# A change to a kernel

A Trainium2 kernel in Tile. Each change is traced through the code before it is run; then its result is given, and at the end why.

## The inputs

From the reference program:

~~~python
D_MODEL = 1024
BATCH = 1
SEQ = 512
DEPTH = 2
SB_HEADS = 4
SB_HEAD_DIM = 128
SB_WIDTH = SB_HEADS * SB_HEAD_DIM
SB_BLOCK = 128
SSM_D_INNER = 3 * D_MODEL // 2
SSM_HEAD_DIM = 64
SSM_HEADS = SSM_D_INNER // SSM_HEAD_DIM
SSM_GROUPS = 8
SSM_STATE = 128
SSM_CONV = 4
SSM_CHUNK = 128
SSM_CONV_DIM = SSM_D_INNER + 2 * SSM_GROUPS * SSM_STATE
FFN_HIDDEN = 2816
NORM_EPS = 1e-6
DT_MIN = 1e-3
DT_MAX = 1e-1
IN_WIDTH = 3 * SB_WIDTH + SSM_D_INNER + SSM_CONV_DIM + SSM_HEADS + 2 * D_MODEL
IN_SPLITS = (
    SB_WIDTH,
    2 * SB_WIDTH,
    3 * SB_WIDTH,
    3 * SB_WIDTH + SSM_D_INNER,
    3 * SB_WIDTH + SSM_D_INNER + SSM_CONV_DIM,
    3 * SB_WIDTH + SSM_D_INNER + SSM_CONV_DIM + SSM_HEADS,
    3 * SB_WIDTH + SSM_D_INNER + SSM_CONV_DIM + SSM_HEADS + D_MODEL,
)
kernel_name = "hybrid_stickbreaking_mamba2_macaron"
_drawn_inputs = setup_inputs
def setup_inputs(seed: int = 0) -> dict:
    key = jax.random.key(seed)
    ks = jax.random.split(key, 24)
    def dense(k, shape, fan_in):
        return jax.random.normal(k, shape, jnp.float32) * (fan_in ** -0.5)
    def gain(k, width):
        return 1.0 + 0.02 * jax.random.normal(k, (DEPTH, width), jnp.float32)
    dt = jnp.exp(jax.random.uniform(ks[8], (DEPTH, SSM_HEADS), jnp.float32,
                                    minval=math.log(DT_MIN), maxval=math.log(DT_MAX)))
    dt_bias = dt + jnp.log(-jnp.expm1(-dt))
    a_log = jnp.log(jax.random.uniform(ks[9], (DEPTH, SSM_HEADS), jnp.float32, minval=1.0, maxval=16.0))
    return {
        "x": jax.random.normal(ks[0], (BATCH, SEQ, D_MODEL), jnp.float32),
        "ffn1_norm": gain(ks[1], D_MODEL),
        "ffn1_w_up": dense(ks[2], (DEPTH, D_MODEL, 2 * FFN_HIDDEN), D_MODEL),
        "ffn1_w_down": dense(ks[3], (DEPTH, FFN_HIDDEN, D_MODEL), FFN_HIDDEN),
        "mix_norm": gain(ks[4], D_MODEL),
        "w_in": dense(ks[5], (DEPTH, D_MODEL, IN_WIDTH), D_MODEL),
        "conv_w": dense(ks[6], (DEPTH, SSM_CONV, SSM_CONV_DIM), SSM_CONV),
        "conv_b": 0.02 * jax.random.normal(ks[7], (DEPTH, SSM_CONV_DIM), jnp.float32),
        "dt_bias": dt_bias,
        "a_log": a_log,
        "d_skip": 1.0 + 0.02 * jax.random.normal(ks[10], (DEPTH, SSM_HEADS), jnp.float32),
        "ssm_norm": gain(ks[11], SSM_D_INNER),
        "w_branch_sb": dense(ks[12], (DEPTH, SB_WIDTH, D_MODEL), SB_WIDTH),
        "w_branch_ssm": dense(ks[13], (DEPTH, SSM_D_INNER, D_MODEL), SSM_D_INNER),
        "w_out": dense(ks[14], (DEPTH, D_MODEL, D_MODEL), D_MODEL),
        "ffn2_norm": gain(ks[15], D_MODEL),
        "ffn2_w_up": dense(ks[16], (DEPTH, D_MODEL, 2 * FFN_HIDDEN), D_MODEL),
        "ffn2_w_down": dense(ks[17], (DEPTH, FFN_HIDDEN, D_MODEL), FFN_HIDDEN),
        "final_norm": 1.0 + 0.02 * jax.random.normal(ks[18], (D_MODEL,), jnp.float32),
    }
def setup_inputs(seed=0):
    import zlib
    import numpy as np
    out = dict(_drawn_inputs(seed))
    spreads = {}
    factors = {'ffn1_norm': 4.034,
     'conv_b': 2.958,
     'd_skip': 7.104,
     'ssm_norm': 4.299,
     'ffn2_norm': 5.583,
     'final_norm': 2.906}
    for name, (base, spread) in spreads.items():
        noise = np.random.default_rng([zlib.crc32(name.encode()), seed]).standard_normal(out[name].shape)
        drawn = base * np.exp(spread * noise) if base else spread * noise
        out[name] = __import__('jax').numpy.asarray(drawn.astype(out[name].dtype))
    for name, factor in factors.items():
        out[name] = (out[name] * factor).astype(out[name].dtype)
    return out
~~~

## The kernel

This version passes the check below. Parts that the changes do not touch are left out, as marked.

~~~python
from contextlib import ExitStack
from functools import partial
import concourse.bass as bass
import concourse.tile as tile
from concourse import mybir
from concourse.masks import make_identity
F32 = mybir.dt.float32
F32R = mybir.dt.float32r
I32 = mybir.dt.int32
AF = mybir.ActivationFunctionType
ALU = mybir.AluOpType
PSUM = bass.MemoryType.PSUM
DRAM = bass.MemoryType.DRAM
ENGINES = {mybir.EngineType.SP, mybir.EngineType.PE, mybir.EngineType.Activation, mybir.EngineType.DVE, mybir.EngineType.Pool}
P = 128
SEQ = 512
NT = SEQ // P
DM = 1024
KB = DM // P
DEPTH = 2
SBH = 4
SBW = SBH * P
DIN = 1536
GROUPS = 8
HPG = 3
HD = 64
GW = HPG * HD
HEADS = GROUPS * HPG
FFN = 2816
FB = FFN // P
SLICES = ((0, 8), (8, 16), (16, 22))
SEVEN = ("11", "12", "s2", "s1", "s3", "s4", "22")
STORED = ("11", "12", "s1", "22")
EPS = 1e-6
KCONV = 4
OFF_Q, OFF_K, OFF_V = 0, SBW, 2 * SBW
OFF_Z = 3 * SBW
OFF_X = OFF_Z + DIN
OFF_B = OFF_X + DIN
OFF_C = OFF_B + GROUPS * P
OFF_DT = OFF_C + GROUPS * P
OFF_GS = OFF_DT + HEADS
OFF_GM = OFF_GS + DM
G_FFN1, G_MIX, G_FFN2, G_FIN = 0, 8, 16, 24
G_SSM = 32
G_DTB = 44
G_ALOG = G_DTB + HEADS
G_D = G_ALOG + HEADS
NPAR = G_D + HEADS
EARLY = 6
MERGE_ORDER = tuple(range(EARLY, KB)) + tuple(range(EARLY))
OUT_ORDER = tuple(i // 2 + KB // 2 * (i % 2) for i in range(KB))
TAPS = KCONV + 1
NCONV = (DIN // P + 2 * GROUPS) * TAPS
# ... lines 55 to 73 left out
def conv_at(kind, i):
    if kind == "x":
        return OFF_X + i * P, i * TAPS
    at = (OFF_B, OFF_C)[kind == "c"] + i * P
    return at, (DIN // P + GROUPS * (kind == "c") + i) * TAPS
def ssm_rows():
    rows = []
    for p in range(GROUPS // 2):
        a, b = 2 * p * GW, (2 * p + 1) * GW
        rows += list(range(a, a + P)) + list(range(b, b + P))
        rows += list(range(a + P, a + GW)) + list(range(b + P, b + GW))
    return rows
def qkv_order():
    for h in range(SBH):
        yield from (("q", h), ("k", h))
        if h == SBH - 2:
            for u in range(NT):
                yield "v", u
def pairs_from(layer, f):
    return {(0, 1): 6, (1, 1): 2}.get((layer, f), 0)
def leading(layer, f):
    return [(layer, f, "pair", j, part) for j, parts in
            ((0, SEVEN[:2]), (2, SEVEN[:2]), (0, SEVEN[2:]), (2, SEVEN[2:])) for part in parts]
def unit_order(layer):
    def ffn(f):
        for s, (j0, j1) in enumerate(SLICES):
            if s == 0 and not pairs_from(layer, f):
                for key in leading(layer, f):
                    yield key, KB
                j0 = 4
            for j in range(j0, j1):
                if j < pairs_from(layer, f):
                    yield (layer, f, "gate", j), KB
                    yield (layer, f, "up", j), KB
                elif j % 2 == 0:
                    for part in SEVEN:
# ... lines 110 to 121 left out
    for m in MERGE_ORDER[:2]:
        yield (layer, "bsb", m), SBH
    for i, m in enumerate(MERGE_ORDER):
        yield (layer, "bssm", m, 0), 6
        yield (layer, "bssm", m, 1), 6
        if i + 2 < KB:
            yield (layer, "bsb", MERGE_ORDER[i + 2]), SBH
    for m in OUT_ORDER:
        yield (layer, "out", m), KB
    yield from ffn(2)
def all_units():
    table, off = {}, 0
    for layer in range(DEPTH):
        for key, n in unit_order(layer):
            table[key] = (off, n)
            if "pair" not in key or key[-1] in STORED:
                off += n * P * P
    return table, off
class Builder:
    LOOK = 2
    AHEAD = 4
    PITCH = 5
    ROOM = 3
    def __init__(self, ctx, tc, xT, wflat, par, taps, out):
# ... lines 146 to 149 left out
        self.keys = list(self.units)
        self.pos = 0
        self.raw, self.loaded = [], []
        self.count = 0
# ... lines 154 to 157 left out
        for i, key in enumerate(self.keys):
            if key[2:] == ("gate", 0):
                first = i + 4
            if key[2:] == ("pair", 0, "11"):
                first = i - 4
                for n, part in enumerate(("s2", "s1", "s3")):
                    self.early.setdefault(first + n, []).append(key[:-1] + (part,))
            elif "pair" in key and key[-2] and key[-1] in ("s1", "s3"):
                self.early.setdefault(max(first, i - (5 if key[-1] == "s1" else 4)), []).append(key)
        self.logs = True
    def name(self, s):
        self.count += 1
        return f"{s}_{self.count}"
    def t(self, pool, shape, tag, dtype=F32, bufs=None):
        return pool.tile(list(shape), dtype, tag=tag, name=self.name(tag), bufs=bufs)
    def tables(self, logs):
        if logs and not self.logs:
            self.nc.scalar.preload_act_table_set("natural_log_exp_and_others")
        self.logs = logs
    def spawn(self, gen, wait=0, first=False):
        self.side.insert(0 if first else len(self.side), [gen, wait])
    def tick(self):
        self.now += 1
        for task in list(self.side):
            task[1] -= 1
            if task[1] <= 0:
                try:
                    task[1] = next(task[0])
                except StopIteration:
                    self.side.remove(task)
    def gather(self, wait=0, group=False):
        self.burst = self.now + wait
        self.free = dict(pt=1, pa=0) if group else dict(pt=2, pa=1)
    def meet(self, tag, limit):
        while self.burst != self.now or not self.free[tag]:
            if limit <= 0 and self.burst <= self.now:
                self.gather(1)
            limit -= 1
            yield 1
        self.free[tag] -= 1
    def flush(self):
        while self.side:
            self.tick()
    def take(self, tag):
        while not self.room[tag]:
            yield 1
        self.room[tag] -= 1
        return self.t(self.mp, [P, SEQ], tag, bufs=self.ROOM)
    def give(self, *tags):
        for tag in tags:
            self.room[tag] += 1
    def stored(self, key):
        off, n = self.units[key]
        return self.wflat[off:off + n * P * P].rearrange("(p f) -> p f", p=P)
    def fetch(self, i):
        key = self.keys[i]
        raw = None
        if "pair" not in key or key[-1] in ("11", "12", "22"):
            raw = self.t(self.wraw, [P, KB * P], "wraw")
            self.nc.sync.dma_start(raw[:, :self.units[key][1] * P], self.stored(key))
            if key[-1] in ("11", "12"):
                self.sums[key] = raw
        self.raw.append(raw)
        for key in self.early.get(i, ()):
            raw = self.t(self.sx, [P, KB * P], key[-1], bufs=1 if key[-1] == "s2" else 2)
            self.nc.sync.dma_start(raw, self.stored(key[:-1] + ("s1",)))
            self.spawn(self.onto(key, raw), 9)
    def onto(self, key, raw):
        for part in {"s1": ("22",), "s3": ("11",), "s2": ("22", "11"), "s4": ("12",)}[key[-1]]:
            self.nc.gpsimd.dma_start(raw, self.stored(key[:-1] + (part,)), accum_op=ALU.add)
            if key[-1] != "s2" or part == "11":
                self.sums[key] = raw
            yield 9
    def add(self, key):
        base = key[:-1]
        if key[-1] == "s2":
            r = self.sums[key] = self.t(self.sx, [P, KB * P], "s2", bufs=1)
            a, b = self.sums[base + ("s1",)], self.sums.pop(base + ("11",))
        else:
            r = a = self.sums[base + ("s2",)]
            b = self.sums.pop(base + ("12",))
        self.nc.vector.tensor_tensor(r, a, b, op=ALU.add)
        yield 1
    def convert(self, i):
        nc = self.nc
        key = self.keys[i]
        n = self.units[key][1] * P
        raw, self.raw[i] = self.raw[i], None
        if key[-1] in ("s1", "s3"):
            raw = self.sums[key] if key[-1] == "s1" else self.sums.pop(key)
        elif key[-1] in ("s2", "s4"):
            while key[2:] == ("pair", 0, "s4") and key not in self.sums:
                yield 1
            raw = self.sums[key[:-1] + ("s2",)]
        hi = self.t(self.wsp, [P, KB * P], "whi", F32R)
        lo = self.t(self.wsp, [P, KB * P], "wlo", F32R)
        nc.scalar.copy(hi[:, :n], raw[:, :n])
        yield 2
        nc.vector.tensor_tensor(lo[:, :n], raw[:, :n], hi[:, :n].bitcast(F32), op=ALU.subtract)
        self.loaded[i] = (hi, lo)
        if key[2:] == ("pair", 0, "s2"):
            self.spawn(self.onto(key[:-1] + ("s4",), raw), 2)
    def ahead(self, look=LOOK):
        last = len(self.keys) - 1
        while len(self.loaded) <= min(self.pos + look, last):
            i = len(self.loaded)
            while len(self.raw) <= i:
                self.fetch(len(self.raw))
            self.loaded.append(None)
            self.spawn(self.convert(i), first=True)
        while len(self.raw) <= min(self.pos + self.AHEAD, last) and len(self.raw) - len(self.loaded) < 2:
            self.fetch(len(self.raw))
        for i in range(self.summed, min(self.pos + self.LOOK + 1, last) + 1):
            if self.keys[i][-1] in ("s2", "s4") and self.keys[i][-2]:
                self.spawn(self.add(self.keys[i]))
            self.summed = i + 1
    def unit(self, *key, ahead=True):
        assert self.keys[self.pos] == key, (self.keys[self.pos], key)
        if ahead:
            self.ahead()
        w = self.loaded[self.pos]
        assert w is not None, key
        self.loaded[self.pos] = None
        self.pos += 1
        return w
    def mm3(self, ps, a, b, start, stop, **kw):
        mm = self.nc.tensor.matmul
        mm(ps, a[0], b[0], start=start, stop=False, **kw)
        mm(ps, a[1], b[0], start=False, stop=False, **kw)
        mm(ps, a[0], b[1], start=False, stop=stop, **kw)
    def dense(self, ps, w, rhs, k0, k1, start=True, stop=True, each=None, base=None):
        for k in range(k0, k1):
            ks = slice((k - (k0 if base is None else base)) * P, (k - (k0 if base is None else base) + 1) * P)
            self.mm3(ps, (w[0][:, ks], w[1][:, ks]), rhs[k], start and k == k0, stop and k == k1 - 1)
            if each is not None:
                next(each, None)
            self.tick()
    def product(self, rhs, *key):
        ps = self.t(self.pmm, [P, SEQ], "mm")
        self.dense(ps, self.unit(*key), rhs, 0, self.units[key][1])
        return ps
    def project(self, *key, swap=False, aside=False):
        ps = self.t(self.pa, [P, SEQ], "pa") if aside else self.t(self.pmm, [P, SEQ], "mm")
        w, normed = self.unit(*key), self.normed
        if swap and not normed and self.scaled_blocks >= KB // 2:
            new = []
            each = self.swapped(new)
            for _ in range(len(self.hx)):
                next(each)
            self.dense(ps, w, self.h, 0, KB, each=each)
            self.h, self.normed = new, True
        else:
            self.dense(ps, w, self.h, 0, KB)
        return ps, normed
    def swapped(self, new):
        nc = self.nc
        for k in range(KB):
            hi, lo = self.hx[k] if k < len(self.hx) else self.pair(self.hp, ("hhi", "hlo"))
            new.append((hi, lo))
            nc.scalar.copy(hi, self.tt[k])
            nc.vector.tensor_tensor(lo, self.tt[k], hi.bitcast(F32), op=ALU.subtract)
            yield
    def scale_blocks(self, gain):
        while self.rs is None:
            yield 1
        for k in range(KB):
            self.nc.vector.scalar_tensor_tensor(self.tt[k], self.x[k], gain[:, k:k + 1], self.rs,
                                                op0=ALU.mult, op1=ALU.mult)
            self.scaled_blocks = k + 1
            yield 1
    def combine(self, k, gain):
        nc, half, m = self.nc, SEQ // 2, k + KB // 2
        a, b = slice(0, half), slice(half, SEQ)
        x = self.x[k]
        u, v = (self.t(self.tp, [P, SEQ], "uv", bufs=4) for _ in range(2))
        nc.scalar.activation(u[:, b], x[:, b], AF.Copy, scale=gain[:, k:k + 1])
        nc.scalar.activation(v, self.x[m], AF.Copy, scale=gain[:, m:m + 1])
        yield 2
        nc.vector.scalar_tensor_tensor(u[:, a], x[:, a], gain[:, k:k + 1], u[:, b], op0=ALU.mult, op1=ALU.subtract)
        nc.vector.tensor_tensor(u[:, b], v[:, b], u[:, b], op=ALU.subtract)
        yield 1
        nc.vector.scalar_tensor_tensor(v[:, b], u[:, a], -1.0, v[:, b], op0=ALU.mult, op1=ALU.subtract)
        nc.vector.scalar_tensor_tensor(v[:, a], v[:, b], -1.0, v[:, a], op0=ALU.mult, op1=ALU.subtract)
        gap = 1 if m == KB - 1 else 2
        yield gap
        two = []
        for t in (u, v):
            two.append(self.t(self.tp, [P, SEQ], "th", F32R, bufs=KB))
            nc.scalar.copy(two[-1], t)
            yield gap
        for i, t, hi in zip((k, m), (u, v), two):
            lo = self.t(self.tp, [P, SEQ], "tl", F32R, bufs=KB)
            nc.vector.tensor_tensor(lo, t, hi.bitcast(F32), op=ALU.subtract)
            self.diff[i] = (hi, lo)
            yield 1
    def open_norm(self, tiles, gain):
        self.tt, self.normed, self.scaled_blocks = tiles, False, 0
        self.spawn(self.scale_blocks(gain))
    def split(self, parts, src, scale=None):
        hi, lo = parts
        if scale is None:
            self.nc.scalar.copy(hi, src)
        else:
            self.nc.scalar.activation(hi, src, AF.Copy, scale=scale)
        yield 1
        if scale is None:
            self.nc.vector.tensor_tensor(lo, src, hi.bitcast(F32), op=ALU.subtract)
        else:
            self.nc.vector.scalar_tensor_tensor(lo, src, scale, hi.bitcast(F32), op0=ALU.mult, op1=ALU.subtract)
    def pair(self, pool, tags, shape=(P, SEQ)):
        return tuple(self.t(pool, shape, tag, F32R) for tag in tags)
# ... lines 369 to 371 left out
        def weights(i, cs):
            off, _ = self.units[self.keys[i]]
            src = self.wflat[off:off + KB * P * P].rearrange("(p f) -> p f", p=P)
            nc.sync.dma_start(self.raw[i][:, cs], src[:, cs])
# ... lines 376 to 381 left out
    def opening(self, gain):
# ... lines 383 to 385 left out
        for _ in raws:
            w.append((self.t(self.wsp, [P, KB * P], "whi", F32R), self.t(self.wsp, [P, KB * P], "wlo", F32R)))
        ps = [self.t(self.pa, [P, SEQ], "pa") for _ in raws]
        for k in range(KB):
# ... lines 390 to 398 left out
            for a, b in ((0, 0), (1, 0), (0, 1)):
                for p, parts in zip(ps, w):
                    nc.tensor.matmul(p, parts[a][:, ks], h[b], start=k + a + b == 0, stop=k == KB - 1 and b == 1)
            if k == KB - 1:
                self.ahead()
            self.tick()
            self.tick()
        self.tick()
        self.pos = 2
        return ps
    def consts(self):
        nc = self.nc
        c = self.cst
        self.ident = c.tile([P, P], F32, name="ident")
        make_identity(nc, self.ident)
        self.ones = c.tile([P, P], F32, name="ones")
        nc.vector.memset(self.ones, 1.0)
        small = c.tile([P, 1 + NT], F32, name="small")
# ... lines 417 to 419 left out
        self.nones = c.tile([P, P], F32R, name="nones")
        self.ntri = c.tile([P, P], F32R, name="ntri")
        with self.tc.tile_pool(name="cst_tmp", bufs=1, reuse_waits="tile") as tp:
            neg = tp.tile([P, P], F32, name="neg")
            nc.vector.memset(neg, -1.0)
            nc.vector.tensor_copy(self.nones, neg)
            tri = tp.tile([P, P], F32, name="tri")
            nc.gpsimd.affine_select(out=tri, in_=neg, pattern=[[-1, P]], compare_op=ALU.is_ge, fill=0.0,
                                    base=0, channel_multiplier=1)
            nc.vector.tensor_copy(self.ntri, tri)
        self.upto = c.tile([P, P], F32, name="upto")
        nc.gpsimd.affine_select(out=self.upto, in_=self.ones, pattern=[[1, P]], compare_op=ALU.is_ge, fill=0.0,
                                base=0, channel_multiplier=-1)
    def norm_start(self):
        self.h, self.diff = [None] * KB, [None] * KB
        self.rs = None
    def norm_split(self, m, gain):
        nc, x = self.nc, self.x[m]
        hi, lo = self.pair(self.hp, ("hhi", "hlo"))
        nc.scalar.activation(hi, x, AF.Copy, scale=gain[:, m:m + 1])
        yield 1
        nc.vector.scalar_tensor_tensor(lo, x, gain[:, m:m + 1], hi.bitcast(F32), op0=ALU.mult, op1=ALU.subtract)
        self.h[m] = (hi, lo)
    def norm_square(self, m):
        nc, x = self.nc, self.x[m]
        if m == 0:
            self.acc = self.t(self.nrm, [P, SEQ], "acc")
            nc.scalar.activation(self.acc, x, AF.Square)
            return
        sq = self.tt[m] if self.pos <= 8 else self.t(self.nrm, [P, SEQ], "sq")
        nc.scalar.activation(sq, x, AF.Square)
        yield 1
        nc.vector.tensor_tensor(self.acc, self.acc, sq, op=ALU.add)
    def norm_end(self, wait, gap=2):
# ... lines 454 to 461 left out
        for part in two:
            nc.tensor.matmul(ps, self.nones, part, start=part is two[0], stop=part is two[1])
        yield 3
        y, t = self.t(self.nrm, [P, SEQ], "rs"), self.t(self.nrm, [P, SEQ], "acc")
# ... lines 466 to 474 left out
    def scaled(self, r, ps, scale=None):
        nc = self.nc
        while self.rs is None:
            yield 1
        if scale is None:
            nc.vector.tensor_tensor(r, ps, self.rs, op=ALU.mult)
        else:
            nc.vector.scalar_tensor_tensor(r, ps, scale, self.rs, op0=ALU.mult, op1=ALU.mult)
    def gate(self, pg, g):
        nc = self.nc
        yield from self.scaled(g, pg)
        yield 3
        self.tables(False)
        nc.scalar.activation(g, g, AF.Silu)
        yield 1
        nc.vector.tensor_tensor(g, g, self.rs, op=ALU.mult)
        self.gated[g.name] = True
    def up(self, pu, g, fp, parts):
        while not self.gated.pop(g.name, False):
            yield 1
        a = self.t(fp, [P, SEQ], "a")
        self.nc.vector.tensor_tensor(a, pu, g, op=ALU.mult)
        yield 2
        yield from self.split(parts, a)
    def pair_of_blocks(self, base, fp, two):
        nc, half, n = self.nc, SEQ // 2, KB // 2
        a, b = slice(0, half), slice(half, SEQ)
        diff = self.diff
        chain, ps2 = (self.t(self.pmm, [P, SEQ], "mm") for _ in range(2))
        ps3 = self.t(self.pa, [P, SEQ], "pa")
        def product(ps, part, rhs, cols, start):
            hi, lo = self.unit(*base, part)
            for j in range(2):
                for k in range(n):
                    ks = slice((j * n + k) * P, (j * n + k + 1) * P)
                    self.mm3(ps[:, j * half:(j + 1) * half], (hi[:, ks], lo[:, ks]),
                             [r[:, cols] for r in rhs[k]], start and j + k == 0, k == n - 1, skip_group_check=True)
                    if k % 2:
                        self.tick()
        def activate(g, c, cols):
            while self.rs is None:
                yield 1
            norm(nc.gpsimd if c is up1 else nc.vector, g, cols)
            yield 4 if c is up1 else 1
            self.tables(False)
            nc.scalar.activation(g, g, AF.Silu)
            yield 1
            if c is up1:
                norm(nc.gpsimd, g, cols)
                yield 3
            while not c:
                yield 1
            r = self.t(fp, [P, SEQ], "a")
            nc.vector.scalar_tensor_tensor(r, c[0], -1.0, g, op0=ALU.mult, op1=ALU.mult)
            yield 1
            r = r.rearrange("p (j t) -> p j t", j=2)
            yield from self.split([t.rearrange("p (j t) -> p j t", j=2)[:, :, cols] for t in two], r)
        def normed_up(c):
            while self.rs is None:
                yield 1
            norm(nc.gpsimd, c, b)
            yield 3
            up2.append(c)
        def norm(eng, r, cols):
            r = r.rearrange("p (j t) -> p j t", j=2)
            eng.tensor_tensor(r, r, self.rs[:, cols].unsqueeze(1).to_broadcast([P, 2, half]), op=ALU.mult)
        up1, up2 = [], []
        g1, g2 = (self.t(fp, [P, SEQ], "g", bufs=4) for _ in range(2))
        product(chain, "11", self.h[:n], a, True)
        nc.scalar.copy(g1, chain)
        product(ps2, "12", self.h[n:], a, True)
        nc.vector.tensor_tensor(g1, g1, ps2, op=ALU.add)
        self.spawn(activate(g1, up1, a))
        yield
        while None in self.diff:
            self.tick()
        product(chain, "s2", diff[n:], b, False)
        nc.scalar.copy(g2, chain)
        product(ps3, "s1", diff[:n], a, True)
        c = self.t(fp, [P, SEQ], "c", bufs=2)
        nc.scalar.copy(c, ps3)
        product(chain, "s3", diff[:n], b, False)
        nc.vector.tensor_tensor(c, chain, c, op=ALU.add)
        self.spawn(normed_up(c))
        product(ps3, "s4", self.h[n:], b, False)
        nc.vector.tensor_tensor(g2, g2, ps3, op=ALU.add)
        self.spawn(activate(g2, up2, b))
        product(chain, "22", diff[n:], a, False)
        up1.append(chain)
    def down(self, pd, m, gain, last):
        x = self.x[m]
        self.nc.vector.scalar_tensor_tensor(x, pd, 0.5, x, op0=ALU.mult, op1=ALU.add)
        if last:
            yield from self.x_final(m, gain, 2 if self.tp is None else 3)
    def x_final(self, m, gain, gap=2):
        x = self.x[m]
        yield 1
        if gain is not None:
            yield from self.norm_split(m, gain)
            if self.tp is not None and m >= KB // 2:
                self.spawn(self.combine(m - KB // 2, gain), 2)
        else:
# ... lines 577 to 579 left out
        yield from self.norm_square(m)
        if gain is None:
            self.nc.scalar.activation(self.xg[m], x, AF.Copy, scale=self.pars[0][:, G_FIN + m:G_FIN + m + 1])
        if self.xd is not None:
            self.nc.sync.dma_start(self.xd[m], x)
        if m == KB - 1:
            yield from self.norm_end(6, gap)
    def ending(self, base, act, n, fp):
        nc, half = self.nc, SEQ // 2
        blocks, units, squares, self.closing = OUT_ORDER[-3:], {}, {}, False
        gain = self.pars[0][:, G_FIN:G_FIN + KB]
        def block(m, ps, cols):
# ... lines 592 to 595 left out
            nc.scalar.activation(sq, x, AF.Square)
            self.closing = m == KB - 1 and cols.start
            if m == KB - 1:
                squares[cols.start] = sq
# ... lines 600 to 603 left out
        def finish(cols):
            ps = self.t(self.ptr, [P, SEQ], "pt")[:, :half]
            nc.tensor.matmul(ps, self.ones, self.acc[:, cols], start=True, stop=False)
            nc.tensor.matmul(ps, self.ones, squares[cols.start], start=False, stop=True)
            y = self.t(fp, [P, SEQ], "c", bufs=2)[:, :half]
            t, v = (self.t(fp, [P, SEQ], "a")[:, :half] for _ in range(2))
# ... lines 610 to 617 left out
            for m in range(KB):
                if m == 2 and not cols.start:
                    while not self.closing:
                        yield 1
# ... lines 622 to 627 left out
                else:
                    nc.vector.tensor_tensor(r, r, y, op=ALU.mult)
                (nc.scalar if m % 2 and cols.start else nc.sync).dma_start(self.out[m][:, cols], r)
        for m in blocks:
            self.xg[m] = self.t(self.hp, [P, SEQ], "hhi", F32R).bitcast(F32)
        for h in range(2):
            cols = slice(h * half, (h + 1) * half)
            for i, m in enumerate(blocks):
                pool, tag = (self.pa, "pa") if h and i else (self.pmm, "mm")
                ps = self.t(pool, [P, SEQ], tag)[:, :half]
                if h == 0:
                    units[m] = self.unit(*base, m)
                hi, lo = units[m]
                for k in range(n):
# ... lines 642 to 654 left out
    def ffn(self, layer, f, gain, gain_next):
        tc = self.tc
        with tc.tile_pool(name=f"act{layer}{f}", bufs=8, reuse_waits="tile") as ap, \
                tc.tile_pool(name=f"ffn{layer}{f}", bufs=3, reuse_waits="tile") as fp:
            self.gated = {}
            for s, (j0, j1) in enumerate(SLICES):
                act, quads = [], []
                last = s == len(SLICES) - 1
                for j in range(j0, j1):
                    if j % 2 == 0:
                        two = self.pair(ap, ("act", "act"), (P, 2 * SEQ))
                        act += [tuple(t[:, i * SEQ:(i + 1) * SEQ] for t in two) for i in range(2)]
                    if j >= pairs_from(layer, f):
                        if j % 2 == 0:
                            quads.append(self.pair_of_blocks((layer, f, "pair", j), fp, two))
                            next(quads[-1])
                        if j % 2 == 0 and (j or pairs_from(layer, f)):
                            for quad in quads:
                                for _ in quad:
                                    pass
                            quads = []
                        continue
                    g = self.t(fp, [P, SEQ], "g", bufs=4)
                    if self.pos == 0:
                        pg, pu = self.opening(gain)
                        self.spawn(self.gate(pg, g))
                        for k in range(KB // 2):
                            self.spawn(self.combine(k, gain), 12 + 14 * k)
                    else:
                        pg = self.product(self.h, layer, f, "gate", j)
                        self.spawn(self.gate(pg, g))
                        pu = self.product(self.h, layer, f, "up", j)
                    self.spawn(self.up(pu, g, fp, act[-2 + j % 2]))
                n, both = j1 - j0, []
                for m in OUT_ORDER[:2]:
                    both.append((self.t(self.pmm, [P, SEQ], "mm"), self.unit(layer, f, "down", s, m, ahead=m == 0)))
                    self.dense(*both[-1], act, 0, n - 2, stop=False)
                for i, m in enumerate(OUT_ORDER):
                    if last and gain_next is None and i == KB - 3:
                        self.ending((layer, f, "down", s), act, n, fp)
                        break
                    if i < 2:
                        if i:
                            self.ahead(1)
                        ps = both[i][0]
                        self.dense(*both[i], act, n - 2, n, start=False, base=0)
                    else:
                        ps = self.t(self.pmm, [P, SEQ], "mm")
                        self.dense(ps, self.unit(layer, f, "down", s, m), act, 0, n)
                    if last and i == 0:
                        self.norm_start()
                        self.xd = self.t(self.dr, [KB, P, SEQ], "xd") if f == 1 else None
                        if f == 1:
                            self.close_t()
                    self.spawn(self.down(ps, m, gain_next, last))
    def dt_stage(self, layer):
        nc, mp = self.nc, self.mp
        par = self.pars[layer]
        n = HEADS * NT
# ... lines 714 to 755 left out
        self.dt_done = True
    def transposed(self, src, n=NT, aside=False):
        pt = self.t(self.pa, [P, SEQ], "pa") if aside else self.t(self.ptr, [P, SEQ], "pt")
        for c in range(n):
            cs = slice(c * P, (c + 1) * P)
            self.nc.tensor.transpose(pt[:, cs], src[:, cs], self.ident)
        return pt[:, :n * P].rearrange("p (c d) -> p c d", d=P)
# ... lines 763 to 776 left out
    def by_tokens(self, done, n, *key):
# ... lines 778 to 780 left out
        for u in range(NT):
            w = self.unit(*key, u)
            for c in range(NT):
                if u == 0:
                    ps.append(self.t(self.pmm, [P, SEQ], "mm")[:, :n])
                for k in range(2):
                    ks, cs = slice(k * pitch, k * pitch + n), slice(c * P, (c + 1) * P)
                    self.mm3(ps[c], [t[:, cs] for t in self.h[2 * u + k]], [t[:, ks] for t in w],
                             u + k == 0, u == NT - 1 and k == 1)
                    if n == SEQ or c % 2 == 0 or k == 0:
                        self.tick()
                if u == NT - 1:
                    self.spawn(done(c, ps[c]))
    def v_part(self, c, ps):
        two = self.pair(self.yt, ("yt", "yt"))
        yield from self.split(two, ps)
        self.v[c] = two
    def causal(self, ap, op):
        self.nc.gpsimd.affine_select(out=ap, in_=ap, pattern=[[1, P]], compare_op=op, fill=0.0,
                                     base=0, channel_multiplier=-1)
    def attention(self, h, parts):
        nc, mp = self.nc, self.mp
# ... lines 803 to 810 left out
        for i in range(2):
            long = self.t(mp, [P, SEQ + 2 * P], "xs", F32R, bufs=3)
            spt.append([long[:, :SEQ], rest[:, i, :], long[:, SEQ:], short[:, i, :]])
        sums = [self.t(mp, [P, 2, SEQ - P], "y", F32R, bufs=1), self.t(self.nrm, [P, 2, SEQ - 2 * P], "acc", F32R)]
        sums = [[t[:, i, :] for i in range(2)] for t in sums]
        pzs, sps, ws, bufs, behind = {}, {}, {}, {}, {}
        def scores(j):
            n = SEQ - j * P
            js, qs = slice(j * P, (j + 1) * P), slice(j * P, SEQ)
            while not self.scratch_free:
                yield 1
            slot = bufs[j] = self.scratch_free.pop(0)
            e = self.scratch[:, slot, :n]
            pz = pzs[j] = self.t(self.pa, [P, SEQ], "pa")
            self.mm3(pz[:, :n], (k[0][:, js], k[1][:, js]), (q[0][:, qs], q[1][:, qs]), True, True)
            yield 1 if n < 300 else 2
            self.tables(True)
            nc.scalar.activation(e, pz[:, :n], AF.Abs)
            nc.scalar.activation(e, e, AF.Exp, scale=-1.0)
            nc.scalar.activation(e, e, AF.Ln, bias=1.0)
            yield 2 if n < 300 else 3
            nc.vector.scalar_tensor_tensor(e, pz[:, :n], 0.0, e, op0=ALU.max, op1=ALU.add)
            yield 1
            self.causal(e[:, :P], ALU.is_gt)
            yield 1
            two = [s[j] for s in spt]
            yield from self.split(two, e)
            if j == NT - 1:
                behind[j - 1] = two
                yield 2
            elif j:
                while j not in behind:
                    yield 1
                for part in behind[j]:
                    nc.vector.tensor_tensor(e[:, P:], e[:, P:], part.bitcast(F32), op=ALU.add)
                yield 1
                yield from self.split(sums[j - 1], e)
                behind[j - 1] = sums[j - 1]
                if j == 1:
                    yield 1
            else:
                yield 3
            sps[j] = two
        def weights(j):
            n = SEQ - j * P
            while j not in sps:
                yield 1
            pz = pzs[j]
            while j not in behind and j < NT - 1:
                yield 1
            if j == 0:
                yield 1
            for part in behind.get(j, ()):
                nc.tensor.matmul(pz[:, P:n], self.nones, part, start=False, stop=False, skip_group_check=True)
            for part in sps[j]:
                nc.tensor.matmul(pz[:, :n], self.ntri, part, start=False, stop=part is sps[j][1],
                                 skip_group_check=True)
            yield 1 if n < 300 else 2
            w = self.scratch[:, bufs[j], :n]
            nc.scalar.activation(w, pz[:, :n], AF.Exp)
            yield 1
            self.causal(w[:, :P], ALU.is_gt)
            yield 1
            two = self.pair(mp, [("bT", "cT", "btok", "dec")[j]] * 2, (P, n))
            yield from self.split(two, w)
            self.scratch_free.append(bufs[j])
            ws[j] = two
        self.spawn(scores(3), first=True)
        yield 1
        self.spawn(scores(2), first=True)
        self.spawn(weights(3), first=True)
        self.spawn(weights(2), first=True)
        while 3 not in ws:
            yield 1
        self.spawn(scores(1), first=True)
        self.spawn(weights(1), first=True)
        while 2 not in ws:
            yield 1
        self.spawn(scores(0), first=True)
        self.spawn(weights(0), first=True)
        while 0 not in sps:
            yield 1
        yield 1
        self.attention_on = False
        while len(ws) < NT or len(self.v) < NT:
            yield 1
        yield 2
        po = self.t(self.ptr, [P, SEQ], "pt")
        for j in range(NT):
            self.mm3(po[:, j * P:], [t[:, h * P:(h + 1) * P] for t in self.v[j]], ws[j], j == 0, j == NT - 1,
                     skip_group_check=True)
        yield 2
        two = self.pair(self.yo, ("ohi", "olo"))
        yield from self.split(two, po)
        self.y_sb.append(two)
    def opened(self):
        while len(self.y_sb) < SBH or not self.dt_done:
            yield 1
        self.tables(False)
    def conv_block(self, kind, i, ps):
        nc, mp = self.nc, self.mp
        r = yield from self.take("raw")
        u = yield from self.take("cv")
        _, k0 = conv_at(kind, i)
        tap = [self.conv[:, k0 + j:k0 + j + 1] for j in range(TAPS)]
        nc.scalar.activation(u, ps, AF.Identity, scale=tap[KCONV - 1], bias=tap[KCONV])
        yield 2
        for j in range(1, KCONV):
            nc.vector.scalar_tensor_tensor(u[:, j:], ps[:, :SEQ - j], tap[KCONV - 1 - j], u[:, j:],
                                           op0=ALU.mult, op1=ALU.add)
            yield 1
        yield 1
        yield from self.opened()
        nc.scalar.activation(r, u, AF.Tanh)
        yield 1
        if self.cumb is None:
            self.load_cum(0)
        dst = u
# ... lines 929 to 959 left out
    def z_part(self, layer, p, c, ps):
# ... lines 961 to 972 left out
        z = self.t(self.mp, [P, 2 * GW], "z", bufs=NT)
        if len(self.y_sb) < SBH or not self.dt_done:
            nc.scalar.copy(z, ps)
            yield from self.opened()
# ... lines 977 to 981 left out
        else:
            self.tables(False)
            nc.scalar.activation(z, ps, AF.Tanh, scale=0.5)
            yield 1
# ... lines 986 to 988 left out
    def load_cum(self, g):
        self.cumb = self.t(self.mp, [P, HPG, SEQ], "cumb", bufs=1)
        self.nc.sync.dma_start(self.cumb, self.cum_d[g * HPG:(g + 1) * HPG, :].partition_broadcast(P))
    def next_cum(self, g):
        self.load_cum(g)
        yield 1
    def ssd_group(self, layer, g):
# ... lines 996 to 1009 left out
        def heads(ap):
            return ap.rearrange("p (h d) -> p h d", d=HD)
        def wide(ap):
            return ap.unsqueeze(2).to_broadcast([P, HPG, HD])
        def col(band, c):
            return tok[:, band, h0:h0 + HPG, c]
        def span(c):
            return slice(c * P, (c + 1) * P)
        def prepare(c):
# ... lines 1019 to 1030 left out
            nc.gpsimd.affine_select(out=dec, in_=dec, pattern=[[0, HPG], [1, P]], compare_op=ALU.is_ge, fill=0.0,
                                    base=0, channel_multiplier=-1)
            nc.gpsimd.tensor_tensor(heads(y[:, c, :]), x, wide(par[:, G_D + h0:G_D + h0 + HPG]), op=ALU.mult)
        def inner(c):
            pc = self.t(self.ptr, [P, SEQ], "pt")
            pu = pc[:, P:P + GW]
            nc.tensor.matmul(pc[:, :P], bt[:, span(c)], ct[:, span(c)], start=True, stop=True)
            if c < NT - 1:
                nc.tensor.matmul(pu, btok[:, c, :], xws[c].rearrange("p h d -> p (h d)"), start=True, stop=True)
                new = states[c] = self.t(mp, [P, GW], "state")
                if c:
# ... lines 1042 to 1045 left out
            if c == 0:
                nc.vector.tensor_copy(states[c], pu)
            elif c < NT - 1:
                nc.vector.tensor_tensor(states[c], pu, states[c], op=ALU.add)
        def outer(c):
            py = self.t(self.pa, [P, SEQ], "pa")
# ... lines 1052 to 1072 left out
            nc.scalar.activation(sq, yc, AF.Square, accum_out=ss[:, c:c + 1])
            finished.append(c)
        self.spawn(prepare(0))
        yield 3
        self.spawn(inner(0))
        self.spawn(prepare(1))
        for c in range(NT):
# ... lines 1080 to 1084 left out
            if c + 2 < NT:
                self.spawn(prepare(c + 2), 1)
            elif c + 2 == NT and g < GROUPS - 1:
                self.spawn(self.next_cum(g + 1), 5)
        while len(finished) < NT:
# ... lines 1090 to 1103 left out
        for c in range(NT):
            nc.scalar.activation(tail[:, c, side], y[:, c, P:], AF.Copy, scale=rstd[:, c:c + 1])
        self.ssd_on = False
        todo = [(yn, 3 * (g // 2) + g % 2)]
        if g % 2:
            todo.append((tail, 3 * (g // 2) + 2))
        for src, blk in todo:
            yield 6 if src is yn else 4
            yield from self.meet("pa", 4 if g < GROUPS - 1 else 0)
            pt = self.transposed(src.rearrange("p c d -> p (c d)"), aside=True).rearrange("p c d -> p (c d)")
            if src is yn:
                self.give("raw")
            yield 1
# ... lines 1117 to 1123 left out
    def sigma(self, ps, r, spill=None):
        yield 1
        if len(self.y_sb) < SBH or not self.dt_done:
            self.nc.scalar.copy(r, ps)
            ps = r
        yield from self.opened()
        self.nc.scalar.activation(r, ps, AF.Tanh, scale=0.5)
        if spill is None:
            self.gated[r.name] = True
        else:
            yield 5
            self.nc.sync.dma_start(spill, r)
    def gated_part(self, ps, r):
        while r.name not in self.gated:
            yield 1
        self.nc.vector.scalar_tensor_tensor(r, r, 1.0, ps, op0=ALU.add, op1=ALU.mult)
    def merge(self, ps, gs, gm, mg):
        yield from self.gated_part(ps, gm)
        self.nc.vector.tensor_tensor(gs, gs, gm, op=ALU.add)
        yield 1
        two = self.pair(mg, ("mhi", "mlo"))
        yield from self.split(two, gs)
        self.merged.append(two)
    def mix_out(self, ps, m, gain):
        x = self.x[m]
        self.nc.vector.scalar_tensor_tensor(x, ps, 0.5, x, op0=ALU.mult, op1=ALU.add)
        yield from self.x_final(m, gain)
    def mixer(self, layer):
# ... lines 1152 to 1155 left out
        self.hx = []
        first = []
        order = list(qkv_order())
        for i in range(4):
            while i == 3 and self.scaled_blocks < KB // 2:
                self.tick()
            first.append(self.project(layer, *order[i], swap=i == 3, aside=i < 2))
        xd, self.xd = self.xd, None
        self.xpool.__exit__(None, None, None)
        with ExitStack() as mix:
            enter = mix.enter_context
            branches = ExitStack()
            edge = branches.enter_context(
                tc.tile_pool(name=f"edge{layer}", bufs=1, side="right", reuse_waits="tile"))
            self.t(edge, [P, 96], "edge")
            self.yo = branches.enter_context(
                tc.tile_pool(name=f"yo{layer}", bufs=SBH, side="right", reuse_waits="tile"))
            self.yt = branches.enter_context(
                tc.tile_pool(name=f"yt{layer}", bufs=24, side="right", reuse_waits="tile"))
            gp = enter(tc.tile_pool(name=f"gates{layer}", bufs=2, reuse_waits="tile"))
            gates, self.gated = {}, {}
            self.gd = self.t(self.dr, [2 * EARLY, P, SEQ], "gd")
            def open_gate(t, m):
                ps, _ = self.project(layer, t, m)
                r = self.t(gp, [P, SEQ], t)
                self.spawn(self.sigma(ps, r, self.gd[2 * m + (t == "gm")] if m < EARLY else None))
                return r
            def branch_sb(m):
                self.spawn(self.gated_part(self.product(self.y_sb, layer, "bsb", m), gates[m][0]))
            with tc.tile_pool(name=f"mp{layer}", bufs=2, reuse_waits="tile") as self.mp:
                self.attention_on, self.ssd_on, self.dt_done = False, False, False
                self.groups_left, self.cumb = GROUPS, None
                self.room = {"raw": self.ROOM, "cv": self.ROOM, "xs": 3, "z": NT}
                self.v, self.ssm = {}, [{} for _ in range(GROUPS)]
                self.scratch, self.scratch_free = self.t(self.mp, [P, HPG, SEQ], "cumb", bufs=1), list(range(HPG))
                parts = [{} for _ in range(SBH)]
                for i, (t, h) in enumerate(order):
                    if t == "v":
# ... lines 1194 to 1215 left out
            with tc.tile_pool(name=f"mg{layer}", bufs=KB, reuse_waits="tile") as mg, \
                    tc.tile_pool(name=f"gr{layer}", bufs=2, reuse_waits="tile") as gr:
                self.merged = []
                def refill(i):
                    m = MERGE_ORDER[i]
                    gates[m] = [self.t((gp, gr)[i // 2 % 2], [P, SEQ], t) for t in ("gs", "gm")]
                    for r, src in zip(gates[m], self.gd[2 * m:2 * m + 2]):
                        nc.sync.dma_start(r, src)
                        self.gated[r.name] = True
                def merge(i, ps):
                    yield from self.merge(ps, *gates.pop(MERGE_ORDER[i]), mg)
                    if i + 4 < KB:
                        refill(i + 4)
# ... lines 1229 to 1248 left out
    def open_x(self):
        self.xpool = self.tc.tile_pool(name=self.name("xpool"), bufs=KB, side="right", reuse_waits="tile")
        xp = self.xpool.__enter__()
        self.x = [self.t(xp, [P, SEQ], "x") for _ in range(KB)]
    def open_t(self):
        self.rim = self.tc.tile_pool(name=self.name("rim"), bufs=1, side="right", reuse_waits="tile")
        self.t(self.rim.__enter__(), [P, 80], "rim")
        self.tpool = self.tc.tile_pool(name=self.name("tpool"), bufs=2, side="right", reuse_waits="tile")
        self.tp = self.tpool.__enter__()
        self.spool = self.tc.tile_pool(name=self.name("spool"), bufs=2, side="right", reuse_waits="tile")
        self.sx = self.spool.__enter__()
    def close_t(self):
        self.spool.__exit__(None, None, None)
        self.tpool.__exit__(None, None, None)
        self.rim.__exit__(None, None, None)
        self.tp = None
    def build(self):
        nc, tc, enter = self.nc, self.tc, self.ctx.enter_context
        self.cst = enter(tc.tile_pool(name="cst", bufs=1))
        self.nrm = enter(tc.tile_pool(name="nrm", bufs=1))
        self.hp = enter(tc.tile_pool(name="hp", bufs=KB))
        self.wraw = enter(tc.tile_pool(name="wraw", bufs=3))
        self.wsp = enter(tc.tile_pool(name="wsp", bufs=3))
        self.dr = enter(tc.tile_pool(name="dr", bufs=2, space=DRAM))
        self.pmm = enter(tc.tile_pool(name="pmm", bufs=4, space=PSUM))
        self.pa = enter(tc.tile_pool(name="pa", bufs=2, space=PSUM))
        self.ptr = enter(tc.tile_pool(name="ptr", bufs=2, space=PSUM))
# ... lines 1276 to 1279 left out
        self.pars = [self.cst.tile([P, NPAR], F32, name=f"par{layer}") for layer in range(DEPTH)]
# ... lines 1281 to 1289 left out
        for layer in range(DEPTH):
# ... lines 1291 to 1299 left out
def decoder(tc, xT, wflat, par, taps, out):
    with ExitStack() as ctx:
        with tc.manual_schedule(engines=ENGINES):
            Builder(ctx, tc, xT, wflat, par, taps, out).build()
# ... lines 1304 to 1309 left out
    for layer in range(DEPTH):
# ... lines 1311 to 1360 left out
    for layer in range(DEPTH):
# ... lines 1362 to 1378 left out
def kernel(**inputs):
# ... lines 1380 to 1386 left out
    for name, a in lay_out(inputs).items():
        a = _np.ascontiguousarray(a)
        arrays[f"in_{name}_dram"] = a
        args.append(nc.dram_tensor(f"in_{name}_dram", a.shape, _mybir.dt.from_np(a.dtype), kind="ExternalInput").ap())
    out = nc.dram_tensor("out_0_dram", (KB, P, SEQ), _mybir.dt.float32, kind="ExternalOutput").ap()
# ... lines 1392 to 1397 left out
~~~

## The check

Each version is built for the chip and then run in the instruction-level simulator with its race detector on. The run must end, and the outputs must be finite and agree with the reference within bounds. A version can fail by a data race, a semaphore race, a deadlock, NaN or inf, wrong values, a read of memory that it has not written, or a refusal by the build. The simulator fills memory that was never written with NaN and refuses most reads of bytes that still belong to an earlier tile. Tile gives a tile its slot at its first write; tiles of one tag take their slots in the order in which the code first writes them, while other ready work may be reordered; a deadlock over slots is found when the kernel is built.

## Change 1, to the kernel above

~~~diff
--- before.py
+++ after.py
@@ -264,7 +264,7 @@
             while len(self.raw) <= i:
                 self.fetch(len(self.raw))
             self.loaded.append(None)
-            self.spawn(self.convert(i), first=True)
+            self.spawn(self.convert(i), first=self.pos > 4)
         while len(self.raw) <= min(self.pos + self.AHEAD, last) and len(self.raw) - len(self.loaded) < 2:
             self.fetch(len(self.raw))
         for i in range(self.summed, min(self.pos + self.LOOK + 1, last) + 1):
@@ -515,7 +515,7 @@
             while self.rs is None:
                 yield 1
             norm(nc.gpsimd if c is up1 else nc.vector, g, cols)
-            yield 4 if c is up1 else 1
+            yield (6 if lead else 4) if c is up1 else 1
             self.tables(False)
             nc.scalar.activation(g, g, AF.Silu)
             yield 1
@@ -539,6 +539,7 @@
             r = r.rearrange("p (j t) -> p j t", j=2)
             eng.tensor_tensor(r, r, self.rs[:, cols].unsqueeze(1).to_broadcast([P, 2, half]), op=ALU.mult)
         up1, up2 = [], []
+        lead = not pairs_from(*base[:2]) and base[-1] < 4
         g1, g2 = (self.t(fp, [P, SEQ], "g", bufs=4) for _ in range(2))
         product(chain, "11", self.h[:n], a, True)
         nc.scalar.copy(g1, chain)
@@ -681,9 +682,19 @@
                         for k in range(KB // 2):
                             self.spawn(self.combine(k, gain), 12 + 14 * k)
                     else:
-                        pg = self.product(self.h, layer, f, "gate", j)
-                        self.spawn(self.gate(pg, g))
-                        pu = self.product(self.h, layer, f, "up", j)
+                        names = [(layer, f, t, j) for t in ("gate", "up")]
+                        one = [(self.t(self.pmm, [P, SEQ], "mm"), self.unit(*names[0]))]
+                        self.dense(*one[0], self.h, 0, KB - (j == 0), stop=j > 0)
+                        if j:
+                            self.spawn(self.gate(one[0][0], g))
+                        one.append((self.t(self.pmm, [P, SEQ], "mm"), self.unit(*names[1], ahead=j > 0)))
+                        self.dense(*one[1], self.h, 0, KB - (j == 0), stop=j > 0)
+                        if j == 0:
+                            self.dense(*one[0], self.h, KB - 1, KB, start=False, base=0)
+                            self.spawn(self.gate(one[0][0], g))
+                            self.ahead(1)
+                            self.dense(*one[1], self.h, KB - 1, KB, start=False, base=0)
+                        pg, pu = one[0][0], one[1][0]
                     self.spawn(self.up(pu, g, fp, act[-2 + j % 2]))
                 n, both = j1 - j0, []
                 for m in OUT_ORDER[:2]:
@@ -837,7 +848,7 @@
             yield from self.split(two, e)
             if j == NT - 1:
                 behind[j - 1] = two
-                yield 2
+                yield 3 if h == 0 else 2
             elif j:
                 while j not in behind:
                     yield 1
@@ -894,7 +905,7 @@
         self.attention_on = False
         while len(ws) < NT or len(self.v) < NT:
             yield 1
-        yield 2
+        yield 3 if h < SBH - 1 else 2
         po = self.t(self.ptr, [P, SEQ], "pt")
         for j in range(NT):
             self.mm3(po[:, j * P:], [t[:, h * P:(h + 1) * P] for t in self.v[j]], ws[j], j == 0, j == NT - 1,
~~~

### Trace

1. The hunks, in order.
 - `ahead`: `self.spawn(self.convert(i), first=self.pos > 4)` puts early converts at the tail of `side` instead of its head. Touches tags `whi`, `wlo` (3 slots each) and ACT/DVE order.
 - `activate`: the up1 pause becomes `(6 if lead else 4)`. Touches tags `g`, `a` and bank `chain`.
 - `lead` is a new closure name in `pair_of_blocks`.
 - `ffn`: `product` is inlined. For j == 0, gate and up each run k 0..6, then k = 7. Touches two `mm` banks, `whi/wlo`, `self.h`.
 - `scores`: `yield 3 if h == 0 else 2` before `sps[3] = two`.
 - `attention`: `yield 3 if h < SBH - 1 else 2` before `po`. Touches tags `pt`, `bT/cT/btok/dec`, `yo`.

2. Convert order: can `assert w is not None` fire? A spawned task has wait 0, so it runs on the next tick from either end of the list. `convert` issues the `hi` copy, yields 2, and sets `loaded[i]` on the third tick. List position changes order within a tick, not the tick. In `opening`, `self.ahead()` at k = 7 is followed by three ticks (two in the loop, one after it), so unit 2 is loaded exactly when `self.pos = 2` is reached. The opening's loading lines are partly left out. Units 3 and 4 are spawned at pos 2 and have the 8 ticks of one dense before pos 3. The assert holds.

3. Convert order: can a slot cycle arise? Before, `insert(0)` placed convert 4 in front of convert 3. Now 3 runs before 4. `whi` has 3 slots: units 0, 1, 2, then 3 on 0's slot and 4 on 1's. All matmuls of units 0 and 1 are issued inside `opening` before pos becomes 2, so both releases precede the new writers in program order. At pos 3 unit 5 takes the slot of 2, whose matmuls finished issuing before pos 3's `unit`. Pos 4 repeats this with 6 and 3. Raw tiles are fetched in index order as before: raw 6 waits on convert 3's subtract, which waits on the `hi` copy and on raw 3, already ahead of it on the queue.

4. `lead`: is it bound when read? `lead = not pairs_from(*base[:2]) and base[-1] < 4` runs before the first `self.spawn(activate(...))`, and a generator body starts only at a tick. `base` is `(layer, f, "pair", j)`, so `base[:2]` is (layer, f) and `base[-1]` is j. It is true for f = 2, j = 0 and 2.

5. The two extra ticks of Silu: can `chain`'s bank or a `g` slot be wanted too early? Trips for f = 2: quad 0 runs 11 and 12, then quad 2 runs 11 and 12 (4 ticks each), then quad 0 runs s2, s1, s3, s4, 22 (20 ticks), then quad 2 the same. The four `mm` banks hold chain0, ps2, chain2, ps2. The read of chain0 follows `up1.append(chain)`. With `rs` ready, quad 0's gate work needs about 11 ticks and has 8 + 20 before the append; quad 2's has 20 from quad 0's tail plus 20 of its own. The gate product is therefore finished before the append, and the chain read falls at the same place as before. `while self.rs is None` can hold the start back, and `norm_end` is partly left out, but two ticks sit well inside that slack. The four `g` tiles cover both quads, and the next pair writes `g1` only after a further product.

6. The split gate/up: which trips reach it? `pairs_from` gives 6 for (0,1) and 2 for (1,1). Layer 0, j = 0 goes through `opening` since pos is 0; j = 1..5 use `stop=True` and `ahead=True`, the same calls as `product` made. Only layer 1, f = 1, j = 0 takes the split.

7. Accumulation of the split. The gate's first call covers k = 0..6, with `start and k == k0` true once and `stop=False`. The second call has k0 = 7, `start=False, base=0`, so ks is 7*128..8*128, the right weight block, and stop is true at k = 7. Up is identical on its own tile. Two live tiles do not share a bank, so up's start cannot clear gate's written bits: the Trainium skill's PSUM page confines a first matmul's clearing to the 2 KiB bank and the quadrants it writes. Nothing reads either bank before its k = 7, since `gate` is spawned after its own last block and `up` after both.

8. Who writes `h` before it is read? Block 7 comes last: `down` updates x on the first tick, `x_final` pauses, `norm_split` writes hi on the second tick and stores `self.h[7]` on the third. Gate alone ticks 7 times before any k = 7 is built. Blocks 3 and below were handed out earlier in OUT_ORDER. No None is indexed.

9. Weights across the split, with gate at position p. At `unit(gate)` the call to `ahead` covers p+2; slots hold p, p+1, p+2. `unit(up, ahead=False)` needs p+1, which was spawned at p-1 and has had 7 ticks. Suspicion: does p+3, which needs p's slot, get written before gate's k = 7 is issued? It is spawned by `self.ahead(1)` at pos p+2 (limit p+3), after gate's k = 7. Its copy comes at the tick after up's k = 7, so no writer precedes the last reader. Then `unit(gate 1)` at p+2 spawns p+4 on p+1's slot, also already read. p+3 then has 8 ticks before its own unit. The raw fetches catch up at pos p+2, and `early` work is keyed to fetch p+4, which still happens at pos p.

10. Does delaying gate 0 starve a later bank? Gate 0 and up 0 finish at about tick 16; `gate` then needs roughly 6 ticks and `up` reads right after. j = 1 uses the other two `mm` banks for 16 ticks; pair 2's `chain` takes gate 0's bank at about 32 and `ps2` takes up 0's at about 36. Both reads are issued before that unless `rs` is very late.

11. `scores`, h == 0: `sps[3]` is set one tick later, so `weights(3)` polls once more. `behind[2]` is still set before the yield, and `scores(1)` starts on `3 not in ws`, so its `pa` bank follows pz3's Exp read in program order. Every dependant polls, none counts ticks.

12. `po` one tick later: can the next head overwrite `ws`? Each `dec` pair fills both slots of its tag. Let S be the tick of `sps[0]`. `weights(0)` issues matmuls at S+2, Exp at S+4 and sets `ws[0]` at S+7, so `po` falls at about S+11 when v is ready. `attention_on` drops at about S+1. A head started then comes to its first `dec` write some ticks later than `po`. Three ticks remain. If v is late, `po` falls three ticks after it; the mixer lines that start each head are left out, so that margin cannot be counted. `y_sb` order keeps, since the heads run in sequence, and `yo` has SBH slots.

13. Weighing. No certain fault appears. The riskiest new accesses are the `whi` slot of gate 0 under the split, closed by `ahead=j > 0` and the late `self.ahead(1)`, and the later `po` against the next head's `ws` pair, closed by the count in step 12 except for an unseen start time. The forecast is a pass, with a slot deadlock in attention as the remaining chance.

Verdict before the run: it passes the check (chance of passing: 77 in 100).

### Result

The version passed the check. It also gave the right result on a Trainium2 chip.

## Why change 1 passed

A near version deadlocked:

~~~text
DeadlockException: Deadlock detected!
Tile whi_2090_12442 (needed by I-12444, InstTensorCopy from kernel.py::254) is waiting for a slot of tag 'whi' of pool 'wsp' (bufs=3); all of that tag's slots are held by whi_2054_12299, whi_2065_12340, whi_2079_12396.
Tile wraw_2124_12640 (needed by I-12641, InstDMACopy from kernel.py::217) is waiting for a slot of tag 'wraw' of pool 'wraw' (bufs=3); all of that tag's slots are held by wraw_2064_12335, wraw_2076_12387, wraw_2089_12437.
If the tiles on a line above must be live at the same time, raise bufs= for their tag or give some of them another tag.
  line 1402, in kernel: with _tile.TileContext(nc) as tc:
~~~

From that version to this one:

~~~diff
--- before.py
+++ after.py
@@ -688,9 +688,10 @@
                         if j:
                             self.spawn(self.gate(one[0][0], g))
-                        one.append((self.t(self.pmm, [P, SEQ], "mm"), self.unit(*names[1])))
+                        one.append((self.t(self.pmm, [P, SEQ], "mm"), self.unit(*names[1], ahead=j > 0)))
                         self.dense(*one[1], self.h, 0, KB - (j == 0), stop=j > 0)
                         if j == 0:
                             self.dense(*one[0], self.h, KB - 1, KB, start=False, base=0)
                             self.spawn(self.gate(one[0][0], g))
+                            self.ahead(1)
                             self.dense(*one[1], self.h, KB - 1, KB, start=False, base=0)
                         pg, pu = one[0][0], one[1][0]
~~~

The riskiest place is the split gate/up of layer 1, f = 1, j = 0. Gate's unit p is read again at k = 7, after up's first seven blocks, and `whi` has three slots. `unit(*names[1], ahead=j > 0)` skips the look-ahead at p+1, and `self.ahead(1)` spawns `convert(p+3)` only after gate's k = 7 has been issued. Unit p's last reader therefore precedes, in the code, the copy that takes its slot.

The near version let `unit` call `ahead` at p+1, so that copy was issued from up's first tick, ahead of gate's k = 7. The message fits: `whi_2090_12442` waits at the TensorCopy while `whi_2054_12299`, `whi_2065_12340` and `whi_2079_12396` hold the slots, likely p, p+1 and p+2.

How the cycle closes is likely, since the message does not print it and `norm_end` is partly left out. The blocked ACT copy stands before the ACT work that feeds `norm_end`'s `self.nones` matmul, and that matmul stands before gate's k = 7 on TensorE. The `wraw` line looks like a consequence: raw p+3 stays held by the unfinished convert.

The rule comes from the code's order and the message: a slot's next writer must not sit ahead of its last reader in a way that the reader must wait for.

The trace in hindsight. Step 9 decided it: it asked whether p+3 is written before gate's k = 7 is issued and closed this with `self.ahead(1)`, the line the near version lacks. It did not name the `norm_end` link. Its "has had 7 ticks" is an undercount: `convert(p+1)` was spawned at p-1 and also ran through the six ticks of that down unit's `dense`, so it had at least 13, which leaves the conclusion standing.

Step 12 is off by three: "Three ticks remain". `weights(0)` is inserted at the head of the list, so `ws[0]` is seen at S+7 and `yield 3` puts `po` at S+10; a head started at S+1 first writes `dec` at about S+16, so six ticks remain. Its case of late v, and the start of the next head, rested on left-out `mixer` lines. Step 5's start of `rs` rested on left-out `norm_end` lines.

The pass settles both doubts for this build: no slot deadlock, and right values in the simulator and on the chip.

To carry over. When an accumulation is split so that a weight tile is read again later, check that the look-ahead which refills that tile's slot is called only after the last read has been issued, and trace which work on the refill's engine the reader's queue needs.
